# A change to a kernel

A Trainium2 kernel in raw Bass. Each change is traced through the code before it is run; then its result is given, and at the end why.

## The inputs

From the reference program:

~~~python
D_MODEL = 1024
BATCH = 1
SEQ = 256
DEPTH = 2
GRID_W = 64
CTX_LEN = 256
N_MIXERS = 4
HEAD_DIM = 64
ATTN_SCALE = HEAD_DIM ** -0.5
ROPE_THETA = 10000.0
NORM_EPS = 1e-6
Q_BLOCK = 128
N_MOD = 6
DA_HEADS = D_MODEL // (2 * HEAD_DIM)
NA_HEADS = D_MODEL // HEAD_DIM
NA_ROWS_MAX = 8
NA_COLS = 16
LRU_WIDTH = D_MODEL
LRU_BLOCK = 256
LRU_BLOCKS = LRU_WIDTH // LRU_BLOCK
LRU_CONV = 4
LRU_C = 8.0
GQA_Q_HEADS = D_MODEL // HEAD_DIM
GQA_KV_HEADS = GQA_Q_HEADS // 4
D_FF = 4 * D_MODEL
N_FOX = 6
N_DSA = 5
N_SB = 5
N_IDX_HEADS = 8
IDX_DIM = 64
TOPK_MAX = 256
N_MEM = 256
N_CA_HEADS = 4
CA_HEAD_DIM = 128
D_FF_2 = 2816
N_BRANCH = 3
HALF_STEP = 0.5
FGATE_BIAS_OFFSET = 3.0
FOX_W = N_FOX * HEAD_DIM
DSA_W = N_DSA * HEAD_DIM
SB_W = N_SB * HEAD_DIM
CA_W = N_CA_HEADS * CA_HEAD_DIM
IN_SPLITS = (3 * FOX_W, N_FOX, 3 * DSA_W, N_IDX_HEADS * IDX_DIM, IDX_DIM, N_IDX_HEADS, 3 * SB_W, N_BRANCH * D_MODEL)
_drawn_inputs = setup_inputs
def setup_inputs(seed=0):
    out = dict(first_inputs(seed))
    for name, value in second_inputs(seed + 1).items():
        if name != "x":
            out[name + "_2"] = value
    return out
def setup_inputs(seed=0):
    import zlib
    import numpy as np
    out = dict(_drawn_inputs(seed))
    spreads = {}
    factors = {'norm1_g': 6.374,
     'norm2_g': 3.005,
     'a_q_norm_g': 8.0,
     'a_k_norm_g': 8.0,
     'a_lambda_q1': 4.54,
     'a_lambda_k1': 5.833,
     'a_lambda_q2': 4.504,
     'a_lambda_k2': 5.464,
     'a_subln_g': 5.749,
     'b_q_norm_g': 8.0,
     'b_k_norm_g': 8.0,
     'b_rpb': 8.0,
     'ffn1_norm_2': 4.157,
     'mix_norm_2': 2.883,
     'b_fgate_2': 49.704,
     'ca_norm_2': 8.0,
     'mem_norm_2': 8.0,
     'ffn2_norm_2': 5.457,
     'final_norm_2': 7.895}
    for name, (base, spread) in spreads.items():
        noise = np.random.default_rng([zlib.crc32(name.encode()), seed]).standard_normal(out[name].shape)
        drawn = base * np.exp(spread * noise) if base else spread * noise
        out[name] = jnp.asarray(drawn.astype(out[name].dtype))
    for name, factor in factors.items():
        out[name] = (out[name] * factor).astype(out[name].dtype)
    return out
~~~

## The kernel

This version passes the check below. Parts that the changes do not touch are left out, as marked.

~~~python
import math
from contextlib import ExitStack
import numpy as np
import concourse.bass as bass
from concourse import mybir
F32 = mybir.dt.float32
F32R = mybir.dt.float32r
I32 = mybir.dt.int32
ALU = mybir.AluOpType
ACT = mybir.ActivationFunctionType
AXIS = mybir.AxisListType
P = 128
D = 1024
KT = D // P
S = 256
CTX = slice(0, S)
LAT = slice(S, 2 * S)
ALL = slice(0, 2 * S)
DEPTH = 2
HEAD = 64
GRID_W = 64
FF1 = 4 * D
FF2 = 2816
# ... lines 24 to 33 left out
N_FOX, N_DSA, N_SB, N_IDX = 6, 5, 5, 8
TOPK = min(256, S // 4)
LAST_Q = HEAD + N_IDX
FOX_W, DSA_W, SB_W = N_FOX * HEAD, N_DSA * HEAD, N_SB * HEAD
CA_HEADS, CA_W = 4, 512
O_FOX = 0
O_FG = 3 * FOX_W
O_DSA = O_FG + N_FOX
O_IQ = O_DSA + 3 * DSA_W
O_IK = O_IQ + N_IDX * HEAD
O_IW = O_IK + HEAD
# ... lines 45 to 51 left out
RING = 3
SPLIT = 2
# ... lines 54 to 69 left out
def constant_pack():
# ... lines 71 to 111 left out
    half = HEAD // 2
# ... lines 113 to 117 left out
class Pool:
    def __init__(self, banks, full, free):
        self.banks, self.full, self.free = banks, full, free
        self.n, self.emptied, self.where, self.otherwise = 0, 0, {}, set()
# ... lines 122 to 126 left out
    def take(self, key):
        assert key not in self.where, key
        t = self.where[key] = self.n
        self.n += 1
        at = self.following()
        self.order.append(at)
        self.left_out = 0
        self.last[at] = t
        return self.banks[at]
# ... lines 136 to 139 left out
    def taken(self):
        return self.last.get(self.following(), -1) + 1
    def nth(self, key):
        return self.where[key] + 1
    def bank(self, key):
        t = self.where[key]
        while self.emptied in self.otherwise:
            self.emptied += 1
        assert t == self.emptied, (key, t, self.emptied)
        self.emptied += 1
        return self.banks[self.order[t]]
    def emptied_otherwise(self, key):
        self.otherwise.add(self.where[key])
class Seen:
    def __init__(self):
        self.count = {}
    def more(self, sem, n=1):
        self.count[sem.name] = self.count.get(sem.name, 0) + n
        return self.count[sem.name]
# ... lines 159 to 164 left out
MASK_FROM = 3
# ... lines 166 to 169 left out
def stick_step(i, lag):
    h, rest = divmod(i - lag, 2)
    return h if rest == 0 and 0 <= h < N_SB else None
# ... lines 173 to 179 stand in the diff
    if i < STICK_FROM:
# ... lines 181 to 190 stand in the diff
    return n if QK_MOD <= n < LATER_MOD else None
MOD_GROUPS = ((0, FIRST_MOD), (FIRST_MOD, 16), (FIRST_MOD + 16, 16), (FIRST_MOD + 32, 8))
MOD_COPIED = {18: 2, 32: 3}
# ... lines 194 to 202 left out
def program(nc, I, out):
    ctx = ExitStack()
    with ctx:
        start = (nc.sbuf_base + 31) // 32 * 32
        here, where = [start], {}
        ctx.enter_context(nc.sbuf_tensor("arena", [P, ARENA // 4], F32))
        def over(name, shape, at, dt=F32):
            where[name] = at
            return nc.alloc_sbuf_tensor_at(name, shape, dt, offset=at)
        def place(name, shape, dt=F32):
# ... lines 213 to 220 left out
        XT = place("XT", [P, KT, 2 * S])
        HTh = place("HTh", [P, KT, 2 * S], F32R)
        HTl = place("HTl", [P, KT, 2 * S], F32R)
        HTf = over("HTf", [P, KT, 2 * S], where["HTh"])
        Oa = over("Oa", [P, KT, 2 * S], where["HTl"])
# ... lines 226 to 233 stand in the diff
        con = place("con", [P, PACK.shape[1]])
        cols = place("cols", [P, N_ROWS])
        MOD = place("MOD", [P, DEPTH, N_MOD * KT, 2])
# ... lines 237 to 239 left out
        bfg = place("bfg", [P, DEPTH, N_FOX])
        RS = place("RS", [P, 2 * S])
        RM = place("RM", [P, S])
        XQ = place("XQ", [P, 2, 2 * S])
# ... lines 244 to 249 left out
        TMP = place("TMP", [P, 2, 512])
        SQ = place("SQ", [P, 2, 512])
        RQ = place("RQ", [P, 2, 512])
# ... lines 253 to 266 left out
        wix = place("wix", [P, 2, N_IDX])
        fg = place("fg", [P, 2, N_FOX])
        fgw = place("fgw", [P, 2, P])
        fga = place("fga", [P, 2, N_FOX])
        def squares(k):
            return Pb[:, k, :] if k < 6 else Lb[:, k - 6, :]
        def C(name):
            a, n = CONST[name]
            return con[:, a:a + n]
# ... lines 276 to 291 left out
                for c, x in enumerate(bias)]
        FQ, FV = big(0, N_FOX, S), big(1536, 2, FOX_W)
        DQ, DK, DV = big(2304, 3, S), big(3072, 3, S), big(3840, 2, DSA_W)
# ... lines 295 to 301 stand in the diff
        def other_rows(h):
            return own_rows(h + 1)
        Z, ZL = big(4480, 3, 512), big(0, 4, 512)
        M = G[:, 0:KT, :]
# ... lines 306 to 310 left out
        def quarter(t, j):
            return t[:, j // 2, j % 2 * S:(j % 2 + 1) * S]
# ... lines 313 to 331 left out
        a_full, a_free = sem("a_full"), sem("a_free")
        v_full, v_free = sem("v_full"), sem("v_free")
        A, V = Pool(pa, a_full, a_free), Pool(pv, v_full, v_free)
# ... lines 335 to 364 left out
        q_ready = sem("q_ready")
# ... lines 366 to 381 left out
        fb_ready = sem("fb_ready")
        ang_ok = sem("ang_ok")
        rope_ok = sem("rope_ok")
        fe_ready = sem("fe_ready")
        f_ready = sem("f_ready")
# ... lines 387 to 392 left out
        ix_used = sem("ix_used")
        ch_ready = sem("ch_ready")
# ... lines 395 to 408 left out
        WHOLE = slice(0, P)
        def block_of(tiles, width, *parts, split=True):
            blocks.append((split, tiles, width, parts))
# ... lines 412 to 414 left out
        def by_columns(w, c0, c1, n=256, split=True):
            for c in range(c0, c1, n):
                columns(w, c, n, split)
        def halves_of_rows(w, c0, n):
            for r in range(2):
                columns(w[r * D // 2:(r + 1) * D // 2], c0, n)
# ... lines 421 to 452 left out
        def ffn_weights(gu, down):
# ... lines 454 to 456 left out
            half = FF2 // 2
# ... lines 458 to 460 left out
        def head_out(w, heads, last=slice(0, HEAD)):
            full = heads // 2
            for c in range(0, D, 512):
                parts = [(0, full, 0, 512, WHOLE, w[0:full * P, c:c + 512].rearrange("(t p) n -> p t n", p=P))]
                if heads % 2:
                    parts.append((full, 1, 0, 512, last, w[full * P:, c:c + 512].rearrange("(t p) n -> p t n", p=HEAD)))
                block_of((heads + 1) // 2, 512, *parts)
# ... lines 468 to 475 stand in the diff
                    dsa = w[:, o:o + 3 * DSA_W].rearrange("(t p) n -> p t n", p=P)
                    iw = w[:, O_IW:O_IW + N_IDX].rearrange("(t p) n -> p t n", p=P)
                    block_of(KT, P + LAST_Q, (0, KT, 0, HEAD, WHOLE, dsa[:, :, 256:256 + HEAD]),
                             (0, KT, HEAD, N_IDX, WHOLE, iw),
                             (0, KT, LAST_Q, P, WHOLE, dsa[:, :, 256 + HEAD:256 + HEAD + P]))
# ... lines 481 to 491 stand in the diff
            head_out(I["w_sb_out_2"][l], N_SB, slice(HEAD, P))
            by_columns(I["w_out_2"][l], 0, D)
            by_columns(I["ca_w_kv_2"][l], 0, CA_W)
# ... lines 495 to 508 left out
        def halves_of(i):
            _, tiles, width, parts = blocks[i]
# ... lines 511 to 524 left out
        def rotations(l):
            return ([((("iq", l), "qk"), j, IQ[:, j, :]) for j in range(4)] + [(("ik", l), 0, IK[:, 0, :])]
                    + [((("dsa", l), "qk"), j, x[0:HEAD if j == 2 else P, t, :])
                       for j, (x, t) in enumerate(pair_tiles(DQ, DK))])
        def wide_queries(key, j):
            return (2 * j, 2 * j + 1) if key[0][0] == "dsa" and j < N_DSA // 2 else ()
        def memory_tiles(n):
            return range(min(3 * n, KT), min(3 * n + 3, KT))
        def index_steps(n):
            if n < 2:
                return [(0, 4 * n + h) for h in range(4)]
            return [(1, h) for h in ((0, 1, 2, 3), (4, 5), (6, 7))[n - 2]]
# ... lines 537 to 554 left out
        for name, key in (("norm1", "norm1_g"), ("norm2", "norm2_g"), ("bmod", "b_mod"), ("ffn1", "ffn1_norm_2"),
                          ("mix", "mix_norm_2"), ("ca", "ca_norm_2"), ("mem", "mem_norm_2"), ("ffn2", "ffn2_norm_2"),
                          ("subln", "a_subln_g")):
            put_rows(name, I[key].rearrange("l (k p) -> (l k) p", p=P))
        put_rows("final", I["final_norm_2"].rearrange("(k p) -> k p", p=P))
        for name, key in (("aq", "a_q_norm_g"), ("ak", "a_k_norm_g"), ("bq", "b_q_norm_g"), ("bk", "b_k_norm_g")):
# ... lines 561 to 569 left out
        def _(pe):
# ... lines 571 to 577 left out
                m = nc.tensor.transpose(o, x, C("ident"))
# ... lines 579 to 585 left out
            def view(x, i):
                _, tiles, width, _ = blocks[i]
# ... lines 588 to 596 left out
            def passes(o, a, b, first, last):
                for j, (x, y) in enumerate(((a[0], b[1]), (a[1], b[0]), (a[0], b[0]))):
                    m = nc.tensor.matmul(o, lhsT=x, rhs=y, start=first and j == 0, stop=last and j == 2)
                return m
# ... lines 601 to 609 left out
            def group(pool, key, o, pairs):
                if pool.taken():
                    pe.wait_ge(pool.free, pool.taken())
                bank = pool.take(key)
                for i, (a, b, ready) in enumerate(pairs):
                    if ready is not None:
                        ready()
                    last = i == len(pairs) - 1
                    mm(o(bank), a, b, i == 0, last, pool.full if last else None)
# ... lines 619 to 685 left out
            def norm(key, tcols):
                N = tcols.stop - tcols.start
                if key in POOLED:
                    group(A, key, lambda b: b[:, 0:N],
                          [(C("ones")[:, 0:P], squares(0)[:, 0:N],
                            lambda: pe.wait_ge(sum_ready, seen.more(sum_ready, KT - 2))),
                           (C("ones")[:, 0:P], squares(KT - 1)[:, 0:N],
                            lambda: pe.wait_ge(sq_ready, seen.more(sq_ready, KT)))])
                    return
                group(A, key, lambda b: b[:, 0:N],
                      [(C("ones")[:, 0:P], squares(k)[:, 0:N], lambda: pe.wait_ge(sq_ready, seen.more(sq_ready)))
                       for k in range(KT)])
# ... lines 698 to 708 left out
                m = nc.tensor.transpose(V.take(key)[:, 0:n], rows, C("ident")[0:n, 0:n])
# ... lines 710 to 827 left out
            def sub(h):
                return slice(h % 2 * HEAD, h % 2 * HEAD + HEAD)
# ... lines 830 to 862 left out
            def first_layer(i):
# ... lines 864 to 869 left out
                for j in range(order + 2):
                    if j < order:
                        if j % 2 == 0:
                            wh, wl = split_slot()
# ... lines 874 to 904 left out
                if i == 0:
# ... lines 906 to 920 left out
                    def head_done(k):
                        if k == 4:
                            rest_turned()
                        pe.wait_ge(a_free, A.nth((("att", i), "OT", k)))
# ... lines 925 to 956 left out
            def ffn(l, which):
                tag = ("f", l, which)
                for j in range(FF2 // P):
                    wh, wl = split_slot()
# ... lines 961 to 971 left out
                half = FF2 // P // 2
                for n in range(KT):
                    if V.taken():
                        pe.wait_ge(v_free, V.taken())
                    b = V.take(((tag, "dn"), n))
                    for r in range(2):
                        wh, wl = split_slot()
                        for k in range(half):
# ... lines 980 to 995 stand in the diff
                pe.wait_ge(a_free, A.nth((tag, j)))
                n = x.shape[0]
                group(V, (tag, j, "r"), lambda b: b[0:n, 0:S], [(C("halves")[0:n, 0:n], x, None)])
# ... lines 999 to 1031 stand in the diff
                        pe.wait_ge(f_ready, seen.more(f_ready))
                        if V.taken():
                            pe.wait_ge(v_free, V.taken())
                        b = V.take(("cum", l))
# ... lines 1036 to 1048 stand in the diff
                def gate(j):
                    if j % 2 == 0:
                        gate_weights[:] = split_slot()
                    wh, wl = gate_weights
# ... lines 1053 to 1080 left out
                def stick(step_):
# ... lines 1082 to 1100 left out
                    if h is not None:
                        pe.wait_ge(z_att, seen.more(z_att))
                        r, c = slice(0, P), slice(h // 2 * P, h // 2 * P + P)
                        if h == N_SB - 1:
                            r, c = stick_place(h)[0], slice(h * HEAD, h * HEAD + HEAD)
# ... lines 1106 to 1113 stand in the diff
                attention(("mix", l, "att"), units("mix"), mix_scores, mix_values, mix_rows,
                          lambda i: stick(i - STICK_FROM), behind)
                for i in range(len(units("mix")) + 3, MIX_STEPS):
                    stick(i - STICK_FROM)
# ... lines 1118 to 1126 left out
            def cross(l):
# ... lines 1128 to 1132 left out
                pe.wait_ge(a_free, A.nth((("cq", l), 1)))
                def scores(h, t, n):
                    if (h, t) == (2, 0):
                        pe.wait_ge(a_free, A.nth((("cq", l), 3)))
# ... lines 1137 to 1142 left out
                def values(h, t):
                    if t == 0:
                        pe.wait_ge(a_free, A.nth((("cv", l), 1)))
# ... lines 1146 to 1162 left out
            for t in range(2):
                for half in range(2):
                    if A.taken():
                        pe.wait_ge(a_free, A.taken())
# ... lines 1167 to 1171 left out
        def _(act):
            seen = Seen()
            steps = [0]
            def step(ins):
                steps[0] += 1
                ins.then_inc(act_step, 1)
                act.wait_ge(act_step, steps[0])
            qn_base = [0]
            prepared = [0]
            def prepare(parts=(0, 1)):
# ... lines 1182 to 1191 left out
                for half in parts:
                    for rows, a, b in halves_of(i)[half]:
                        ins = nc.scalar.activation(Wh[rows, p % SPLIT, a:b], ring[rows, i % RING, a:b], ACT.Copy)
# ... lines 1195 to 1220 left out
            def shifted(shift, tcols, layer):
                for k in range(KT):
                    act.wait_ge(t_ready, seen.more(t_ready))
                    for half, w in halves(tcols):
                        ins = nc.scalar.activation(HTh[:, k, half], TMP[:, k % 2, half], ACT.Identity,
                                                   bias=MOD[:, layer, shift * KT + k, w:w + 1])
                    ins.then_inc(hi_ready, 1)
            def norm(key, tcols, root, shift=None, mean=XQ[:, 0, :], split=False, layer=0, rest=False):
                N = tcols.stop - tcols.start
                act.wait_ge(a_full, A.nth(key))
                b = A.bank(key)
                inverse_root(root[:, 0:N], mean[:, 0:N], b[:, 0:N], D)
                if rest:
                    prepare((1,))
                if shift is not None:
                    shifted(shift, LAT if key == ("n1", 1) else tcols, layer)
                elif split:
                    for k in range(KT):
                        rounded(quarter(HTh, X_AT + k), TMP[:, k % 2, 0:S])
            def halves(tcols):
                return [x for x in ((CTX, 1), (LAT, 0)) if tcols in (x[0], ALL)]
            def copy(key, dst, src, scale=1.0, func=ACT.Copy):
                act.wait_ge(a_full, A.nth(key))
                b = A.bank(key)
                nc.scalar.activation(dst, src(b), func, scale=scale).then_inc(a_free, 1)
# ... lines 1246 to 1319 left out
            def first_layer(i):
# ... lines 1321 to 1335 left out
                for j in range(len(tiles) + 1):
# ... lines 1337 to 1339 left out
                    for t in ((0, 1) if j == 0 else (j,) if 1 < j < len(tiles) else ()):
                        dst, c, _ = tiles[t]
# ... lines 1342 to 1385 left out
                for c in range(FF1 // P // CHUNK + 1):
# ... lines 1387 to 1390 left out
                    if c < FF1 // P // CHUNK:
                        if c >= 2:
                            act.wait_ge(v_full, V.nth((("dn", i, c - 2), KT - 1)))
# ... lines 1394 to 1415 left out
            def ffn(l, which):
# ... lines 1417 to 1427 left out
                if l == 0 and which == 1:
                    act.wait_ge(ang_ok, seen.more(ang_ok))
                    nc.scalar.activation(C("sin"), C("sin"), ACT.Sin).then_inc(rope_ok, 1)
                    nc.scalar.activation(C("cos"), C("cos"), ACT.Sin).then_inc(rope_ok, 1)
# ... lines 1432 to 1436 left out
                for n in range(KT):
                    prepare()
                    if n:
                        scaled(n - 1)
                        square(n - 1, LAT, ((tag, "dn"), n - 1))
                    if n == KT - 1:
                        scaled(n)
# ... lines 1444 to 1458 stand in the diff
                    if j % 2:
                        prepare()
            def section_values(key, dst):
                prepare()
                n = dst.shape[2]
                for t in range(2):
                    act.wait_ge(a_full, A.nth((key, t)))
                    b = A.bank((key, t))
                    if key[0] == "fv":
                        nc.scalar.activation(fga[:, t, :], b[:, n:n + N_FOX], ACT.Copy)
                    nc.scalar.activation(dst[:, t, :], b[:, 0:n], ACT.Copy).then_inc(a_free, 1)
                prepare()
            def section(tag, q, k):
                pairs_of((tag, "qk"), [x[:, t, :] for x, t in pair_tiles(q, k)], lambda j: SCALE if j < 3 else 1.0)
            def dsa_section(tag):
                for j, (x, t) in enumerate(pair_tiles(DQ, DK)):
                    if j == 2:
                        act.wait_ge(a_full, A.nth(((tag, "qk"), j)))
                        b = A.bank(((tag, "qk"), j))
                        nc.scalar.activation(x[0:HEAD, t, :], b[0:HEAD, 0:S], ACT.Copy, scale=SCALE)
                        nc.scalar.activation(x[HEAD:LAST_Q, t, :], b[HEAD:LAST_Q, 0:S], ACT.Copy).then_inc(a_free, 1)
                    else:
                        copy(((tag, "qk"), j), x[:, t, :], lambda b: b[:, 0:S], SCALE if j < 3 else 1.0)
                    if j % 2:
# ... lines 1483 to 1488 stand in the diff
                    x, scale = (FQ, SCALE) if j < 3 else (FK, 1.0)
                    for h in (j % 3 * 2, j % 3 * 2 + 1):
                        ins = nc.scalar.activation(x[own_rows(h), h, :], b[own_rows(h), 0:S], ACT.Copy, scale=scale)
# ... lines 1492 to 1512 stand in the diff
                        act.wait_ge(v_free, V.nth(("z", l, h)))
                        e = ZL[:, h % 4, :]
                        step(nc.scalar.activation(e, Z[:, h % 3, :], ACT.Abs))
                        step(nc.scalar.activation(e, e, ACT.Exp, scale=-1.0))
                        nc.scalar.activation(e, e, ACT.Ln, bias=C("ones")[:, 0:1]).then_inc(z_log, 1)
                    h = stick_step(step_, 5)
                    if h is not None:
# ... lines 1520 to 1527 stand in the diff
                def beside(i):
                    stick(i - STICK_FROM)
                    j = gate_tile(i - 1) if i else None
                    if j is not None and j % 2:
                        prepare()
                def opened(a, b):
                    act.wait_ge(a_free, A.nth((("g", l), b - 1)))
                    nc.scalar.activation(G[:, a:b, :], G[:, a:b, :], ACT.Sigmoid).then_inc(g_ready, 1)
# ... lines 1536 to 1549 left out
                for n in range(KT):
                    act.wait_ge(t_ready, seen.more(t_ready))
                    nc.scalar.activation(quarter(HTh, M_AT[n]), TMP[:, n % 2, 0:S], ACT.Copy).then_inc(m_hi, 1)
# ... lines 1553 to 1584 left out
            act.wait_ge(v_full, V.nth("cond"))
# ... lines 1586 to 1602 left out
        def _(dve):
# ... lines 1604 to 1606 left out
            def step(ins):
                steps[0] += 1
                ins.then_inc(dve_step, 1)
                dve.wait_ge(dve_step, steps[0])
            def halves(tcols):
                return [x for x in ((CTX, 1), (LAT, 0)) if tcols in (x[0], ALL)]
            def copy_in(key, dst, src, lo=None):
                dve.wait_ge(v_full, V.nth(key))
                b = V.bank(key)
                ins = v.tensor_copy(dst, src(b))
                if lo is not None:
                    step(ins)
                    ins = v.tensor_tensor(lo, src(b), dst.bitcast(F32), ALU.subtract)
                ins.then_inc(v_free, 1)
            prepared = [0]
            def prepare(parts=(0, 1)):
                p = prepared[0]
                if p == len(splits):
                    return
                prepared[0] += parts[-1]
                i = splits[p]
                for half in parts:
                    dve.wait_ge(w_hi, 2 * p + half + 1)
                    for rows, a, b in halves_of(i)[half]:
                        ins = v.tensor_tensor(Wl[rows, p % SPLIT, a:b], ring[rows, i % RING, a:b],
                                              Wh[rows, p % SPLIT, a:b].bitcast(F32), ALU.subtract)
                    ins.then_inc(w_split, 1)
# ... lines 1634 to 1719 left out
            def norm(key, name, k0):
                root(key, RS, S)
                normed_quarters(LAT, lambda k: col(name, k0 + k), RS[:, 0:S], X_AT)
# ... lines 1723 to 1733 left out
            def residual(keys, factor, tiles=range(KT), per_block=0):
                for k in tiles:
                    dve.wait_ge(v_full, V.nth(keys(k)))
                    b = V.bank(keys(k))
                    v.scalar_tensor_tensor(XT[:, k, LAT], b[:, 0:S], factor, XT[:, k, LAT],
                                           ALU.mult, ALU.add).then_inc(v_free, 1)
                    if per_block and (k + 1) % per_block == 0:
                        prepare()
# ... lines 1742 to 1810 left out
            def sub(h):
                return slice(h % 2 * HEAD, h % 2 * HEAD + HEAD)
# ... lines 1813 to 1856 left out
            def first_layer(i):
# ... lines 1858 to 1910 left out
                for c in range(FF1 // P // CHUNK + 1):
# ... lines 1912 to 1915 left out
                    if c < FF1 // P // CHUNK:
                        for j in range(CHUNK):
                            key = (("up", i), c * CHUNK + j)
                            t = TMP[:, j % 2, 0:N]
                            dve.wait_ge(a_free, A.nth(key))
# ... lines 1921 to 1931 left out
            def scaled(name, l, k):
                v.tensor_scalar(TMP[:, k % 2, 0:S], XT[:, k, LAT], col(name, l * KT + k), None, ALU.mult).then_inc(t_ready, 1)
# ... lines 1934 to 1944 left out
            def ffn(l, which):
                tag = ("f", l, which)
                for j in range(FF2 // P):
# ... lines 1948 to 1950 left out
                    dve.wait_ge(v_full, V.nth((tag, "g", j)))
                    b = V.bank((tag, "g", j))
                    v.tensor_tensor(XQ[:, j % 2, 0:S], b[:, 0:S], RS[:, 0:S], ALU.mult).then_inc(v_free, 1)
                    dve.wait_ge(v_full, V.nth((tag, "u", j)))
# ... lines 1955 to 1965 left out
                early = which == 2 and l < DEPTH - 1
                for k in range(KT):
# ... lines 1968 to 1974 stand in the diff
                        if k == KT - 1:
                            scaled_rest(k)
                    prepare((0,) if k == KT - 1 and not early else (0, 1))
            def search(t, part, parts):
# ... lines 1979 to 1989 left out
            def merge(l, br, blocks_=range(2)):
                dve.wait_ge(g_ready, 3 * l + br + 1)
                for n in [4 * c + j for c in blocks_ for j in range(4)]:
                    key = (("br", l, br), n)
                    dve.wait_ge(v_full, V.nth(key))
# ... lines 1995 to 1998 left out
                    v.tensor_tensor(dst, b[:, 0:S], G[:, br * KT + n, :], ALU.mult).then_inc(v_free, 1)
                    if br == 1:
                        dve.wait_ge(v_free, V.nth(key))
                        step(v.tensor_tensor(M[:, n, :], M[:, n, :], dst, ALU.add))
                    if br == 2:
                        dve.wait_ge(v_free, V.nth(key))
                        v.tensor_tensor(TMP[:, n % 2, 0:S], M[:, n, :], dst, ALU.add).then_inc(t_ready, 1)
# ... lines 2006 to 2038 stand in the diff
                        else:
# ... lines 2040 to 2070 stand in the diff
                        copy_in(("z", l, h), Z[:, h % 3, :], lambda b: b[:, 0:512])
                    h = stick_step(step_, 3)
                    if h is not None:
# ... lines 2074 to 2076 left out
                        v.tensor_tensor(z, lb, z, ALU.subtract).then_inc(z_dif, 1)
                    h = stick_step(step_, 4)
                    if h is not None:
                        dve.wait_ge(v_full, V.nth(("za", l, h)))
                        b = V.bank(("za", l, h))
                        v.tensor_tensor(ZL[:, h % 4, :], b[:, 0:512], ZL[:, h % 4, :], ALU.add).then_inc(v_free, 1)
                    h = stick_step(step_, 7)
                    if h is not None:
                        r, j = stick_place(h)
# ... lines 2086 to 2095 stand in the diff
                        prepare()
                def mix_mask(h, t, n):
                    return C("ncausal")[:, t * S:t * S + n] if h < N_FOX else nkeep[:, t, 0:n]
# ... lines 2099 to 2105 left out
                dve.wait_ge(a_free, A.nth((("g", l), GATE_TILES - 1)))
# ... lines 2107 to 2123 left out
            def angles():
# ... lines 2125 to 2139 left out
                cos, sin = C("cos"), C("sin")
# ... lines 2141 to 2144 left out
                v.tensor_scalar(sin, T2, lim, -lim, ALU.min, ALU.max).then_inc(ang_ok, 1)
# ... lines 2146 to 2158 left out
        def _(pool):
# ... lines 2160 to 2163 left out
            def step(ins):
                steps[0] += 1
                ins.then_inc(pool_step, 1)
                pool.wait_ge(pool_step, steps[0])
# ... lines 2168 to 2246 left out
                        nc.gpsimd.tensor_tensor(z, z, C("before"), ALU.mult).then_inc(z_one, 1)
# ... lines 2248 to 2251 left out
                        nc.gpsimd.tensor_tensor(w, w, C("before"), ALU.mult).then_inc(z_att, 1)
# ... lines 2253 to 2304 left out
~~~

## The check

Each version is built for the chip and then run in the instruction-level simulator with its race detector on. The run must end, and the outputs must be finite and agree with the reference within bounds. A version can fail by a data race, a semaphore race, a deadlock, NaN or inf, wrong values, a read of memory that it has not written, or a refusal by the build. The simulator fills memory that was never written with NaN and refuses most reads of bytes that still belong to an earlier tile.

## Change 1, to the kernel above

~~~diff
--- before.py
+++ after.py
@@ -173,7 +173,11 @@
 STICK_STEPS = 2 * (N_SB - 1) + 8
 STICK_FROM = 2 * N_FOX
 MIX_STEPS = STICK_FROM + STICK_STEPS
-TURNS = ((0, 3), (3, 6), (6, 9), (9, 11))
+TURNS = {1: (0, 2), 2: (2, 4), 3: (4, 6), 4: (6, 7), 5: (7, 9), 6: (9, 11)}
+INDEXED = {6: 0, 7: 1, 8: 2, 10: 3, 12: 4}
+SEARCHED = {11: ((0, 0), (0, 1)), 12: ((0, 2),), 13: ((0, 3),), 16: ((1, 0), (1, 1)), 17: ((1, 2), (1, 3)),
+            18: ((1, 4), (1, 5)), 19: ((1, 6), (1, 7))}
+SEARCH_PARTS = (4, 8)
 GATE_TILES = 3 * D // P
 LATE_GATES = GATE_TILES - 4
 def gate_tile(i):
@@ -181,10 +185,6 @@
         return i
     j = STICK_FROM + (i - STICK_FROM) // 2
     return j if (i - STICK_FROM) % 2 == 0 and j < LATE_GATES else None
-def search_part(i):
-    if i < 4:
-        return 0, i, 4
-    return (1, i - 4, 8) if i < STICK_FROM else None
 def modulation_step(i):
     places = (0, 1, 3, 5, 6)
     n = QK_MOD + i // 8 * 5 + (places.index(i % 8) if i % 8 in places else -99)
@@ -226,8 +226,8 @@
         BIG = place("BIG", [P, 14336])
         HID1h = over("HID1h", [P, 2, CHUNK, 2 * S], where["BIG"], F32R)
         HID1l = over("HID1l", [P, 2, CHUNK, 2 * S], where["BIG"] + 4 * 2 * CHUNK * 2 * S, F32R)
-        HID2h = over("HID2h", [P, FF2 // P, S], where["BIG"], F32R)
-        HID2l = over("HID2l", [P, FF2 // P, S], where["BIG"] + 4 * FF2 // P * S, F32R)
+        HID2 = over("HID2", [P, 2, FF2 // P, S], where["BIG"], F32R)
+        HID2h, HID2l = HID2[:, 0, :, :], HID2[:, 1, :, :]
         ring = place("ring", [P, RING, SLOT])
         Wh = place("Wh", [P, SPLIT, SLOT], F32R)
         Wl = place("Wl", [P, SPLIT, SLOT], F32R)
@@ -295,7 +295,7 @@
         IQ, IK = big(4480, 4, S), big(5504, 1, S)
         SQb, SK, SV = big(6016, 3, S), big(6784, 3, S), big(7552, 2, SB_W)
         G = big(8192, GATE_TILES, S)
-        FK, cum = G[:, GATE_TILES - N_FOX:, :], RQ[:, 0, 0:S]
+        FK, cum = G[:, GATE_TILES - N_FOX:, :], RQ[:, 0, S:2 * S]
         DQw = SQ[:, :, :].rearrange("p a (b n) -> p (a b) n", n=S)
         def own_rows(h):
             return slice(h % 2 * HEAD, h % 2 * HEAD + HEAD)
@@ -468,8 +468,9 @@
         def second_weights(l):
             ffn_weights(I["ffn1_w_gu_2"][l], I["ffn1_w_down_2"][l])
             w = I["w_in_2"][l]
-            by_columns(w, O_FOX, 2 * FOX_W)
-            halves_of_rows(w, 2 * FOX_W, FOX_W + N_FOX)
+            by_columns(w, O_IQ, O_IK)
+            ik = w[:, O_IK:O_IK + HEAD].rearrange("(t p) n -> p t n", p=P)
+            block_of(KT, P, *[(0, KT, c, HEAD, WHOLE, ik) for c in (0, HEAD)])
             for o in (O_DSA, O_SB):
                 columns(w, o, 256)
                 if o == O_DSA:
@@ -481,11 +482,10 @@
                 else:
                     columns(w, o + 256, 192)
                 columns(w, o + 448, 256)
+                if o == O_DSA:
+                    by_columns(w, O_FOX, 2 * FOX_W)
+                    halves_of_rows(w, 2 * FOX_W, FOX_W + N_FOX)
                 halves_of_rows(w, o + 2 * DSA_W, DSA_W)
-                if o == O_DSA:
-                    by_columns(w, O_IQ, O_IK)
-                    ik = w[:, O_IK:O_IK + HEAD].rearrange("(t p) n -> p t n", p=P)
-                    block_of(KT, P, *[(0, KT, c, HEAD, WHOLE, ik) for c in (0, HEAD)])
             by_columns(w, O_GATE, O_GATE + 3 * D)
             head_out(I["w_fox_out_2"][l], N_FOX)
             head_out(I["w_dsa_out_2"][l], N_DSA)
@@ -980,16 +980,21 @@
                             kk = r * half + k
                             if n == 0:
                                 pe.wait_ge(lo_ready, seen.more(lo_ready))
-                            m = passes(b[:, 0:S], (wh[:, k, :], wl[:, k, :]), (HID2h[:, kk, :], HID2l[:, kk, :]),
-                                       kk == 0, kk == 2 * half - 1)
+                            if kk:
+                                nc.tensor.matmul(b[:, 0:S], lhsT=wl[:, k, :], rhs=HID2h[:, kk, :], start=False, stop=False)
+                            m = nc.tensor.matmul(b.rearrange("p (a n) -> p a n", a=2), lhsT=wh[:, k, :], rhs=HID2[:, :, kk, :],
+                                                 start=kk == 0, stop=kk == 2 * half - 1)
+                            if kk == 0:
+                                nc.tensor.matmul(b[:, 0:S], lhsT=wl[:, k, :], rhs=HID2h[:, kk, :], start=False, stop=False)
                         if r == 0:
                             half_done(m)
                         else:
                             m.then_inc(v_full, 1)
                             used(V, ((tag, "dn"), n))
-            def section_pairs(tag):
+            def section_pairs(tag, after):
                 for j, (offsets, wide) in enumerate((((0, P), (P, P)), ((0, LAST_Q), (LAST_Q, P)), ((0, P), (P, P)))):
                     linear(A, (tag, "qk"), 2 * j, offsets, hx, S, wide=wide)
+                    after(j)
             def section_values(key, n):
                 tokens_major([(A, (key, t)) for t in range(2)], X_TOKS, n)
             def rotate(tag, j, x):
@@ -999,33 +1004,46 @@
             def mixer(l):
                 pe.wait_ge(const_late, 16)
                 norm(("mix", l), LAT)
-                for n in range(3):
-                    linear(A, ("fqk", l), 2 * n, (0, P), hx, S, n == 0)
-                section_values(("fv", l), FOX_W + N_FOX)
-                tag = ("dsa", l)
-                section_pairs(tag)
-                section_values(("dv", l), DSA_W)
+                turns = rotations(l)
+                def turned(block_):
+                    for key, n, x in turns[slice(*TURNS[block_])]:
+                        rotate(key, n, x)
+                def index(block_):
+                    for t, h in index_steps(INDEXED[block_]):
+                        nk = P * (t + 1)
+                        group(A, ("ix", l, t, h), lambda b: b[:, 0:nk],
+                              [(IQ[sub(h), h // 2, t * P:(t + 1) * P], IK[sub(h), 0, 0:nk], None)])
+                def index_weights():
+                    pe.wait_ge(a_free, A.nth(((("dsa", l), "qk"), 2)))
+                    if V.taken():
+                        pe.wait_ge(v_free, V.taken())
+                    b = V.take(("iw", l))
+                    for t in range(2):
+                        m = nc.tensor.transpose(b[:, t * N_IDX:(t + 1) * N_IDX], DQ[HEAD:LAST_Q, 2, t * P:(t + 1) * P],
+                                                C("ident")[HEAD:LAST_Q, HEAD:LAST_Q])
+                    m.then_inc(v_full, 1)
                 for n in range(2):
-                    linear(A, (("iq", l), "qk"), 2 * n, (0, P), hx, S)
+                    linear(A, (("iq", l), "qk"), 2 * n, (0, P), hx, S, n == 0)
+                turned(1)
                 wh, wl = split_slot()
                 group3(A, (("ik", l), 0), lambda b: b[:, 0:S], [((wh[:, k, 0:P], wl[:, k, 0:P]), hx(k)) for k in range(KT)])
                 used(A, (("ik", l), 0))
-                pe.wait_ge(a_free, A.nth(((("dsa", l), "qk"), 2)))
-                if V.taken():
-                    pe.wait_ge(v_free, V.taken())
-                b = V.take(("iw", l))
-                for t in range(2):
-                    m = nc.tensor.transpose(b[:, t * N_IDX:(t + 1) * N_IDX], DQ[HEAD:LAST_Q, 2, t * P:(t + 1) * P],
-                                            C("ident")[HEAD:LAST_Q, HEAD:LAST_Q])
-                m.then_inc(v_full, 1)
-                turns = rotations(l)
-                def index(n):
-                    for t, h in index_steps(n):
-                        nk = P * (t + 1)
-                        group(A, ("ix", l, t, h), lambda b: b[:, 0:nk],
-                              [(IQ[sub(h), h // 2, t * P:(t + 1) * P], IK[sub(h), 0, 0:nk], None)])
-                for key, n, x in turns[slice(*TURNS[0])]:
-                    rotate(key, n, x)
+                turned(2)
+                def after_pair(j):
+                    if j == 2:
+                        index_weights()
+                    turned(3 + j)
+                section_pairs(("dsa", l), after_pair)
+                for n in range(3):
+                    linear(A, ("fqk", l), 2 * n, (0, P), hx, S)
+                    if n == 0:
+                        turned(6)
+                        pe.wait_ge(q_ready, seen.more(q_ready, 5))
+                    index(6 + n)
+                section_values(("fv", l), FOX_W + N_FOX)
+                index(10)
+                section_values(("dv", l), DSA_W)
+                index(12)
                 for j, offsets in enumerate(((0, P), (0, HEAD), (0, P))):
                     linear(A, (("sb", l), "qk"), 2 * j, offsets, hx, S)
                     if j == 0:
@@ -1036,13 +1054,7 @@
                         mm(b[:, 0:P], fgw[:, 0, :], C("upto"), True, True)
                         mm(b[:, P:S], fgw[:, 0, :], C("ones")[:, 0:P], True, False)
                         mm(b[:, P:S], fgw[:, 1, :], C("upto"), False, True, v_full)
-                    for key, n, x in turns[slice(*TURNS[j + 1])]:
-                        rotate(key, n, x)
-                pe.wait_ge(q_ready, seen.more(q_ready, 5))
-                index(0)
                 section_values(("sv", l), SB_W)
-                for n in range(2):
-                    index(1 + n)
                 pe.wait_ge(q_ready, seen.more(q_ready, len(turns) - 5))
                 pe.wait_ge(ch_ready, seen.more(ch_ready))
                 gate_weights = []
@@ -1106,8 +1118,6 @@
                         group(V, ("zo", l, h), lambda b: b[r, 0:S],
                               [(SV[:, t, c], TMP[:, h % 2, t * S:(t + 1) * S], None) for t in range(2)])
                 def behind(i):
-                    if i < 2:
-                        index(3 + i)
                     if gate_tile(i) is not None:
                         gate(gate_tile(i))
                 pe.wait_ge(pads_ready, 1 if l == 0 else 2)
@@ -1444,15 +1454,15 @@
                     prepare()
                 log_exp_table()
                 square(KT - 1, LAT, ((tag, "dn"), KT - 1))
-            def index(l, n):
-                for t, h in index_steps(n):
+            def index(l, block_):
+                for t, h in index_steps(INDEXED[block_]):
                     nk = P * (t + 1)
                     i = h + t * N_IDX
                     act.wait_ge(a_full, A.nth(("ix", l, t, h)))
                     b = A.bank(("ix", l, t, h))
-                    if i >= 2:
-                        act.wait_ge(ix_used, l * 2 * N_IDX + i - 1)
-                    nc.scalar.activation(TMP[:, i % 2, 0:nk], b[:, 0:nk], ACT.Relu).then_inc(a_free, 1)
+                    if i >= 4:
+                        act.wait_ge(ix_used, l * 2 * N_IDX + i - 3)
+                    nc.scalar.activation(quarter(TMP, i % 4)[:, 0:nk], b[:, 0:nk], ACT.Relu).then_inc(a_free, 1)
             def pairs_of(key, dst, scale=lambda j: 1.0, func=ACT.Copy):
                 for j, x in enumerate(dst):
                     copy((key, j), x, lambda b: b[:, 0:S], scale(j), func)
@@ -1483,6 +1493,10 @@
                         prepare()
             def mixer(l):
                 norm(("mix", l), LAT, RS, split=True, rest=True)
+                pairs_of((("iq", l), "qk"), [IQ[:, j, :] for j in range(4)])
+                copy((("ik", l), 0), IK[:, 0, :], lambda b: b[:, 0:S])
+                prepare()
+                dsa_section(("dsa", l))
                 for j in range(N_FOX):
                     act.wait_ge(a_full, A.nth((("fqk", l), j)))
                     b = A.bank((("fqk", l), j))
@@ -1492,21 +1506,17 @@
                     ins.then_inc(a_free, 1)
                     if j % 2:
                         prepare()
+                        index(l, 6 + j // 2)
                 section_values(("fv", l), FV)
-                dsa_section(("dsa", l))
+                index(l, 10)
+                section_values(("dv", l), DV)
                 act.wait_ge(fb_ready, seen.more(fb_ready))
                 step(nc.scalar.activation(fg[:, :, :], fga[:, :, :], ACT.Abs))
                 step(nc.scalar.activation(fg[:, :, :], fg[:, :, :], ACT.Exp, scale=-1.0))
                 nc.scalar.activation(fg[:, :, :], fg[:, :, :], ACT.Ln, bias=C("ones")[:, 0:1]).then_inc(fe_ready, 1)
-                section_values(("dv", l), DV)
-                pairs_of((("iq", l), "qk"), [IQ[:, j, :] for j in range(4)])
-                copy((("ik", l), 0), IK[:, 0, :], lambda b: b[:, 0:S])
-                prepare()
+                index(l, 12)
                 section(("sb", l), SQb, SK)
-                index(l, 0)
                 section_values(("sv", l), SV)
-                for n in range(2):
-                    index(l, 1 + n)
                 def stick(step_):
                     h = stick_step(step_, 1)
                     if h is not None:
@@ -1520,8 +1530,6 @@
                         act.wait_ge(v_free, V.nth(("za", l, h)))
                         nc.scalar.activation(TMP[:, h % 2, :], ZL[:, h % 4, :], ACT.Exp).then_inc(z_exp, 1)
                 def gate_of(i):
-                    if 1 <= i < 3:
-                        index(l, 2 + i)
                     j = gate_tile(i - 1) if i else None
                     if j is not None:
                         copy((("g", l), j), G[:, j, :], lambda b: b[:, 0:S])
@@ -1968,7 +1976,11 @@
                     prepare()
                     if early and k:
                         scaled_rest(k - 1)
-                    residual(lambda k: ((tag, "dn"), k), 0.5, [k])
+                    dve.wait_ge(v_full, V.nth(((tag, "dn"), k)))
+                    b = V.bank(((tag, "dn"), k))
+                    x = XT[:, k, LAT]
+                    step(v.scalar_tensor_tensor(x, b[:, S:2 * S], 0.5, x, ALU.mult, ALU.add))
+                    v.scalar_tensor_tensor(x, b[:, 0:S], 0.5, x, ALU.mult, ALU.add).then_inc(v_free, 1)
                     if early:
                         dve.wait_ge(v_free, V.nth(((tag, "dn"), k)))
                         scaled("ffn1", l + 1, k)
@@ -2006,33 +2018,14 @@
                     if n % 4 == 3:
                         prepare()
             def mixer(l):
-                norm(("mix", l), "mix", l * KT)
-                prepare((1,))
-                for _ in range(3):
-                    prepare()
-                prepare()
-                for t in range(2):
-                    dve.wait_ge(a_free, A.nth((("fv", l), t)))
-                    ins = v.tensor_tensor(fga[:, t, :], fga[:, t, :], bfg[:, l, :], ALU.add)
-                ins.then_inc(fb_ready, 1)
-                dve.wait_ge(fb_ready, seen.more(fb_ready))
-                for _ in range(1 + 5 + 2):
-                    prepare()
-                dve.wait_ge(fe_ready, seen.more(fe_ready))
-                for c in (0, HEAD):
-                    ins = v.scalar_tensor_tensor(fgw[:, :, c:c + N_FOX], fga[:, :, :], 0.0, fg[:, :, :], ALU.min, ALU.subtract)
-                ins.then_inc(f_ready, 1)
-                dve.wait_ge(v_full, V.nth(("iw", l)))
-                b = V.bank(("iw", l))
-                v.tensor_scalar(wix[:, :, :].rearrange("p t h -> p (t h)"), b[:, 0:2 * N_IDX], float(np.float32(N_IDX ** -0.5)),
-                                float(np.float32(HEAD ** -0.5)), ALU.mult, ALU.mult).then_inc(v_free, 1)
-                dve.wait_ge(v_free, V.nth(("iw", l)))
-                prepare()
+                if l == 0:
+                    dve.wait_ge(rope_ok, seen.more(rope_ok, 2))
+                turns = rotations(l)
                 def index(n):
                     for t, h in index_steps(n):
                         i = h + t * N_IDX
                         dve.wait_ge(a_free, A.nth(("ix", l, t, h)))
-                        x = TMP[:, i % 2, 0:P * (t + 1)]
+                        x = quarter(TMP, i % 4)[:, 0:P * (t + 1)]
                         s = score[:, t, 0:P * (t + 1)]
                         if h == 0:
                             ins = v.tensor_scalar(s, x, wix[:, t, h:h + 1], None, ALU.mult)
@@ -2040,31 +2033,53 @@
                             ins = v.scalar_tensor_tensor(s, x, wix[:, t, h:h + 1], s, ALU.mult, ALU.add)
                         ins.then_inc(ix_used, 1)
                         dve.wait_ge(ix_used, seen.more(ix_used))
-                if l == 0:
-                    dve.wait_ge(rope_ok, seen.more(rope_ok, 2))
-                turns = rotations(l)
-                def turned(first, end):
-                    for key, n, x in turns[first:end]:
-                        dve.wait_ge(a_free, A.nth((key, n)))
-                        rotated(x, x.shape[0], (key, n, "r"), C("cos"), C("sin"), wide_queries(key, n))
-                turned(*TURNS[0])
-                for j in range(3):
+                def index_weights():
+                    dve.wait_ge(v_full, V.nth(("iw", l)))
+                    b = V.bank(("iw", l))
+                    v.tensor_scalar(wix[:, :, :].rearrange("p t h -> p (t h)"), b[:, 0:2 * N_IDX], float(np.float32(N_IDX ** -0.5)),
+                                    float(np.float32(HEAD ** -0.5)), ALU.mult, ALU.mult).then_inc(v_free, 1)
+                    dve.wait_ge(v_free, V.nth(("iw", l)))
+                def forget_bias():
+                    for t in range(2):
+                        dve.wait_ge(a_free, A.nth((("fv", l), t)))
+                        ins = v.tensor_tensor(fga[:, t, :], fga[:, t, :], bfg[:, l, :], ALU.add)
+                    ins.then_inc(fb_ready, 1)
+                    dve.wait_ge(fb_ready, seen.more(fb_ready))
+                def forget_gates():
+                    dve.wait_ge(fe_ready, seen.more(fe_ready))
+                    for c in (0, HEAD):
+                        ins = v.scalar_tensor_tensor(fgw[:, :, c:c + N_FOX], fga[:, :, :], 0.0, fg[:, :, :],
+                                                     ALU.min, ALU.subtract)
+                    ins.then_inc(f_ready, 1)
+                def forget_sums():
+                    copy_in(("cum", l), cum, lambda b: b[:, 0:S])
+                    dve.wait_ge(v_free, V.nth(("cum", l)))
+                    for h in range(N_FOX):
+                        r, c = other_rows(h), h if h % 2 else HEAD + h
+                        ins = v.tensor_scalar(FK[r, h, :], cum[r, :], C("ident")[r, c:c + 1], None, ALU.mult)
+                    ins.then_inc(ch_ready, 1)
+                    dve.wait_ge(ch_ready, seen.more(ch_ready))
+                norm(("mix", l), "mix", l * KT)
+                prepare((1,))
+                for b_ in range(2, 20):
                     prepare()
-                    if j == 0:
-                        copy_in(("cum", l), cum, lambda b: b[:, 0:S])
-                        dve.wait_ge(v_free, V.nth(("cum", l)))
-                    turned(*TURNS[j + 1])
-                    if j == 0:
-                        for h in range(N_FOX):
-                            r, c = other_rows(h), h if h % 2 else HEAD + h
-                            ins = v.tensor_scalar(FK[r, h, :], cum[r, :], C("ident")[r, c:c + 1], None, ALU.mult)
-                        ins.then_inc(ch_ready, 1)
-                        dve.wait_ge(ch_ready, seen.more(ch_ready))
-                index(0)
-                for n in range(2):
-                    prepare()
-                for n in range(2):
-                    index(1 + n)
+                    done_ = b_ - 2
+                    if done_ == 5:
+                        index_weights()
+                    if done_ in TURNS:
+                        for key, n, x in turns[slice(*TURNS[done_])]:
+                            dve.wait_ge(a_free, A.nth((key, n)))
+                            rotated(x, x.shape[0], (key, n, "r"), C("cos"), C("sin"), wide_queries(key, n))
+                    if done_ in INDEXED:
+                        index(INDEXED[done_])
+                    if done_ == 10:
+                        forget_bias()
+                    if done_ == 12:
+                        forget_gates()
+                    if done_ == 13:
+                        forget_sums()
+                    for t, part in SEARCHED.get(b_, ()):
+                        search(t, part, SEARCH_PARTS[t])
                 def stick(step_):
                     h = stick_step(step_, 0)
                     if h is not None:
@@ -2086,10 +2101,6 @@
                         hi, lo = [quarter(x, j)[r, :] for x in (HTh, HTl)]
                         copy_in(("zo", l, h), hi, lambda b: b[r, 0:S], lo)
                 def beside(i):
-                    if 1 <= i < 3:
-                        index(2 + i)
-                    if search_part(i) is not None:
-                        search(*search_part(i))
                     stick(i - STICK_FROM)
                     j = gate_tile(i - 2) if i >= 2 else None
                     if j is not None and j % 2:
~~~

### Trace

1. Hunks in order.
 - Constants: `TURNS` becomes a dict. `INDEXED`, `SEARCHED` and `SEARCH_PARTS` are new, and `search_part` goes.
 - `HID2` becomes one [P,2,22,256] tile with two views.
 - `cum` moves from `RQ[:, 0, 0:S]` to `RQ[:, 0, S:2*S]`.
 - The weight block order changes to iq, ik, dsa, fox, fv, dv, sb, sv.
 - PE `ffn` merges two passes into one 512-column matmul.
 - PE `mixer` is reordered, with index steps moved out of `behind`.
 - ACT `index` uses four TMP quarters, and ACT `mixer` is reordered.
 - DVE `ffn` adds two PSUM halves.
 - DVE `mixer` becomes one loop over `b_` = 2..19, and `beside` loses index and search.

2. HID2 layout. One half is 22*256*4 = 22528 bytes; the old low tile started at `4 * FF2 // P * S` = 88*256 = 22528. The same bytes carry the same halves, 45056 of BIG's 57344.

3. Is the merged matmul legal? `HID2[:, :, kk, :]` is [128,2,256], stepping 5632 words within the row, with partitions from dim 0. The output is 512 fp32, one 2 KiB bank, the limit the Trainium skill's PSUM page gives. V banks do hold 512 columns, since `("z", l, h)` is read as `b[:, 0:512]`. How the banks are declared, which decides `b.rearrange`, is left out.

4. Accumulation, kk = 0: the wide matmul has start=True and clears the bank, then `wl` adds into columns 0:256. kk = 10: `wl`, then wide; `half_done(m)` sits on the wide one, the last issued. kk = 21: wide with stop=True carries `v_full`. The skill's TensorE page says matmuls complete in program order, so the increment covers the narrow ones. Columns 256:512 gather wh*low and 0:256 the other two products. `lo_ready` is awaited per kk at n == 0, before the low half is read.

5. DVE tail of ffn: `step(...)` adds `b[:, S:2*S]` and waits on its own completion, then the second add reads the new x and increments `v_free`. Each instruction has one PSUM tensor. The read-after-write is ordered, and the bank is released only after both reads.

6. Weight blocks. Order: iq 0-1, ik 2, dsa 3-5, fox 6-8, fv 9-10, dv 11-12, sb 13-15, sv 16-17. PE consumes 2+1+3+3+2+2+3+2 = 18 in that order. ACT prepares the rest of block 1 in `norm`, then iq 2,3; ik 4; dsa 5,6,7; fqk 8,9,10; fv 11,12; dv 13,14; sb 15,16,17; sv 18,19. DVE prepares `(1,)`, then 2..19. The old DVE count was 3+1+8+1+3+2 = 18, as now.

7. V order. Turns are iq 0-3, ik, dsa 0-5, eleven in all. PE issues [0:2], [2:4], [4:6], [6:7], iw, [7:9], [9:11], cum. DVE at done_ = 1..4 takes the first four; at 5 `index_weights()` precedes the turns; 6 takes [9:11]; 13 takes cum. The assertion in `bank` is met. The rotation of dsa1 (turn 6) falls after linear j=1 and that of dsa3 after j=2, each already produced.

8. A order. PE: iq, ik, dsa, fqk0-1, ix n0, fqk2-3, n1, fqk4-5, n2, fv, n3, dv, n4, sb, sv. ACT `index(l, 6 + j // 2)` at j = 1, 3, 5 gives n0, n1, n2, then 10 after fv and 12 after dv. They agree, and both sides drop the MIX-time index steps.

9. Can the reorder deadlock? First trip: PE's turns 0 and 1 need ACT's iq copies; DVE reaches them at b_=3 after ACT prepares 3, which needs only block 1 used. Middle: ACT prepares 8 before waiting for ix, so DVE's b_=8 can pass, rotate [9:11] and run index n0. PE's `q_ready` 5 needs turns 0-4, done at b_=5. ACT n1 (i=4..7) waits `ix_used` 1..4, supplied at b_=8; n2 waits 5..8 from b_=9; n3 waits 9,10 and n4 waits 11,12, all from b_=10. No edge points back.

10. Forget gate: ACT copies fv and does n3 and dv, then waits `fb_ready`. DVE gives it at b_=12, whose prepare needs ACT's prepare 12, made before n3. `fe_ready` then precedes n4 on ACT, while DVE at b_=14 does n4 before `forget_gates()`. ACT issues both unaided by that, so no cycle. PE's `f_ready` wait follows sb block 13, prepared at b_=13; the cum copy at b_=15 needs sb0-1 copied, which PE issued earlier. It closes.

11. TMP slots: relu i overwrites i-4, and `ix_used >= l*16 + i - 3` means DVE finished it. Earlier norm use of TMP precedes the iq matmuls, which depend on the split low halves. Whether `rotated` or `search` touches quarters 1 and 3 is left out. The old code already let ACT fill TMP quarters 0 and 2 while late rotations ran.

12. Scores: t=0 is complete after n1 (b_=9), and search(0) runs b_=11..13 with parts 0..3. t=1 is complete after n4 (b_=14), and search(1) runs b_=16..19 with parts 0..7. `wix` is written at b_=7, before n0 at b_=8, with a `v_free` wait. The old schedule also interleaved search(0) with index of t=1.

13. `cum`: written and awaited, then read into FK in the same call, with `ch_ready` awaited; no rotation falls in between now. PE's `ch_ready` wait also covers FQ, FK, FV and DV, since b_=15 follows ACT's copies. Scratch of `search` in RQ is left out; the call sits between the two searches.

14. Aliases: IQ at BIG word 4480 lies in old HID2; ACT writes it only after `a_full` of the mix norm, behind every down matmul. Z reuses IQ later than all index reads. Pool's pad writes to FQ and their waits are left out. The moved `rope_ok` wait is satisfied in ACT's layer-0 ffn 1, before the mixer.

15. Weighing: no printed line fails. The riskiest new access is ACT's relu into TMP quarters 1 and 3, closed against DVE's index reads by `act.wait_ge(ix_used, l * 2 * N_IDX + i - 3)`. Residual risk lies in unseen scratch of `rotated` and `search`, then in `b.rearrange`. A pass is expected.

Verdict before the run: it passes the check (chance of passing: 77 in 100).

### Result

The version passed the check.

## Why change 1 passed

A near version deadlocked:

~~~text
DeadlockException: Deadlock detected!
simulate(): machine quiescent with 38 timeline(s) still parked — deadlock:
  core 0 I-20425: parked on SemWait { wait: SyncWait { sync_type: semaphore, id: 103, ant_name: Some("v_free"), wait_mode: sem_ge_imm, wait_value: Some(359), wait_reg: None }, receive_overhead_ns: 8 }
  core 0 I-25645: parked on SemWait { wait: SyncWait { sync_type: semaphore, id: 102, ant_name: Some("v_full"), wait_mode: sem_ge_imm, wait_value: Some(359), wait_reg: None }, receive_overhead_ns: 7 }
[cut]
~~~

From that version to this one:

~~~diff
--- before.py
+++ after.py
@@ -1056,5 +1056,4 @@
                         mm(b[:, P:S], fgw[:, 1, :], C("upto"), False, True, v_full)
                 section_values(("sv", l), SB_W)
-                pe.wait_ge(q_ready, seen.more(q_ready, len(turns) - 5))
                 pe.wait_ge(q_ready, seen.more(q_ready, len(turns) - 5))
                 pe.wait_ge(ch_ready, seen.more(ch_ready))
~~~

The place that could most easily break is PE's count on `q_ready`. Change 1 moves the first wait, `seen.more(q_ready, 5)`, into the `n == 0` trip of the fqk loop. It keeps one `pe.wait_ge(q_ready, seen.more(q_ready, len(turns) - 5))` ahead of the gates. `rotations(l)` lists 4 + 1 + 6 = 11 turns, so the targets, counted from the value before the first mixer (other uses of `q_ready` may lie in lines left out), are 5 and 11 in layer 0, then 16 and 22. All eleven rotations are issued before the second wait, so it can be met, taking one increment per turn (the incrementing line is left out).

The near version repeats that line. `seen.more` adds 6 again, so by the same count PE asks for 17 in layer 0. The six missing increments could come from layer 1 alone, which stands behind PE's own wait.

The shown message does not name `q_ready`. It shows parked waits for `v_full` and `v_free` at the same value, 359. Likely these are engines that wait for one V tile, the 359th, to be filled and then emptied, both behind the stopped PE. The message names neither the engines nor the tile. It is unlikely to be a `("z", l, h)` tile, since `stick(i - STICK_FROM)` takes its first step only at `i` = 12, after attention steps that PE never reached. PE's own entry is likely among those cut.

The rule comes from the code: `more` raises the target at each call, so every call needs its own increments.

The trace in hindsight. The forecast was right. Steps 7 to 10 carried it: the eleven turns, the matching A and V orders, and reorder waits that never point back. Step 9 tested the `q_ready` wait for 5 but no step added the second wait's 6 to reach 11, the sum that the near version breaks. Steps 3, 11, 13 and 14 left doubts on unprinted lines: `b.rearrange`, scratch of `rotated` and `search`, and Pool's pad waits. The pass settles the build, and in the simulator shows no race there; it settles nothing about a chip.

To carry over. When a change moves one of several waits that share a running count, add up all that engine's targets per layer and compare the last with the increments issued before it.
